# A change to a kernel

A Trainium2 kernel in Tile. Each change is traced through the code before it is run; then its result is given, and at the end why.

## The inputs

From the reference program:

~~~python
D_MODEL = 1024
BATCH = 1
SEQ = 1024
DEPTH = 2
N_A_LAYERS = DEPTH // 2
N_B_LAYERS = DEPTH - N_A_LAYERS
HG_HEADS = 8
HG_DIM = D_MODEL // HG_HEADS
HG_CHUNK = 32
SW_Q_HEADS = 16
SW_KV_HEADS = 4
SW_HEAD_DIM = D_MODEL // SW_Q_HEADS
SW_GROUP = SW_Q_HEADS // SW_KV_HEADS
SW_WINDOW = 128
REL_BUCKETS = 32
REL_MAX_DIST = 128
FFN_DIM = 2816
CONV_WIDTH = 3
ALPHA = (2.0 * DEPTH) ** 0.25
BETA = (8.0 * DEPTH) ** -0.25
LN_EPS = 1e-5
RMS_EPS = 1e-6
kernel_name = "yoco_hgrn2_swa_sink_convffn"
_drawn_inputs = setup_inputs
def setup_inputs(seed: int = 0) -> dict:
    key = jax.random.key(seed)
    ks = jax.random.split(key, 24)
    D, F = D_MODEL, FFN_DIM
    kv_dim = SW_KV_HEADS * SW_HEAD_DIM
    nrm = jax.random.normal
    x = nrm(ks[0], (BATCH, SEQ, D), jnp.float32)
    hgrn_w_in = nrm(ks[1], (N_A_LAYERS, D, 4 * D), jnp.float32) * D ** -0.5
    hgrn_w_in = hgrn_w_in.at[..., 2 * D:3 * D].multiply(BETA)
    hgrn_lb_logits = nrm(ks[2], (N_A_LAYERS + 1, D), jnp.float32) * 0.5
    hgrn_gnorm_w = 1.0 + 0.02 * nrm(ks[3], (N_A_LAYERS, HG_DIM), jnp.float32)
    hgrn_w_out = nrm(ks[4], (N_A_LAYERS, D, D), jnp.float32) * D ** -0.5 * BETA
    swa_w_q = nrm(ks[5], (N_B_LAYERS, D, D), jnp.float32) * D ** -0.5
    swa_sinks = nrm(ks[6], (N_B_LAYERS, SW_Q_HEADS), jnp.float32) * 0.5
    swa_w_out = nrm(ks[7], (N_B_LAYERS, D, D), jnp.float32) * D ** -0.5 * BETA
    shared_w_kv = nrm(ks[8], (D, 2 * kv_dim), jnp.float32) * D ** -0.5
    shared_w_kv = shared_w_kv.at[:, kv_dim:].multiply(BETA)
    rel_bias = nrm(ks[9], (REL_BUCKETS, SW_Q_HEADS), jnp.float32) * 0.5
    ffn_w_in = nrm(ks[10], (DEPTH, D, 2 * F), jnp.float32) * D ** -0.5 * BETA
    ffn_conv_w = nrm(ks[11], (DEPTH, CONV_WIDTH, 2 * F), jnp.float32) * CONV_WIDTH ** -0.5
    ffn_conv_b = nrm(ks[12], (DEPTH, 2 * F), jnp.float32) * 0.02
    ffn_w_out = nrm(ks[13], (DEPTH, F, D), jnp.float32) * F ** -0.5 * BETA
    ln_mix_g = 1.0 + 0.02 * nrm(ks[14], (DEPTH, D), jnp.float32)
    ln_mix_b = 0.02 * nrm(ks[15], (DEPTH, D), jnp.float32)
    ln_ffn_g = 1.0 + 0.02 * nrm(ks[16], (DEPTH, D), jnp.float32)
    ln_ffn_b = 0.02 * nrm(ks[17], (DEPTH, D), jnp.float32)
    return {"x": x, "hgrn_w_in": hgrn_w_in, "hgrn_lb_logits": hgrn_lb_logits,
            "hgrn_gnorm_w": hgrn_gnorm_w, "hgrn_w_out": hgrn_w_out,
            "swa_w_q": swa_w_q, "swa_sinks": swa_sinks, "swa_w_out": swa_w_out,
            "shared_w_kv": shared_w_kv, "rel_bias": rel_bias,
            "ffn_w_in": ffn_w_in, "ffn_conv_w": ffn_conv_w, "ffn_conv_b": ffn_conv_b,
            "ffn_w_out": ffn_w_out, "ln_mix_g": ln_mix_g, "ln_mix_b": ln_mix_b,
            "ln_ffn_g": ln_ffn_g, "ln_ffn_b": ln_ffn_b}
def setup_inputs(seed=0):
    import zlib
    import numpy as np
    out = dict(_drawn_inputs(seed))
    spreads = {}
    factors = {'hgrn_lb_logits': 4.483,
     'hgrn_gnorm_w': 25.717,
     'swa_sinks': 37.944,
     'rel_bias': 4.733,
     'ffn_conv_b': 8.0}
    for name, (base, spread) in spreads.items():
        noise = np.random.default_rng([zlib.crc32(name.encode()), seed]).standard_normal(out[name].shape)
        drawn = base * np.exp(spread * noise) if base else spread * noise
        out[name] = __import__('jax').numpy.asarray(drawn.astype(out[name].dtype))
    for name, factor in factors.items():
        out[name] = (out[name] * factor).astype(out[name].dtype)
    return out
~~~

## The kernel

This version passes the check below. Parts that the changes do not touch are left out, as marked.

~~~python
from contextlib import ExitStack, nullcontext
import numpy as np
import concourse.bass as bass
import concourse.tile as tile
from concourse import mybir
from concourse._compat import with_exitstack
from concourse.masks import make_identity
F32 = mybir.dt.float32
F32R = mybir.dt.float32r
U8 = mybir.dt.uint8
AF = mybir.ActivationFunctionType
ALU = mybir.AluOpType
P = 128
S = 1024
D = 1024
NB = S // P
KC = D // P
BL = 32
NH = 8
FF = 2816
NF = FF // P
ALPHA = float(4.0 ** 0.25)
LN_EPS = 1e-5
RMS_EPS = 1e-6
NEG = -3.0e38
BUCKETS = (list(range(16)) + [16] * 3 + [17] * 2 + [18] * 3 + [19] * 3 + [20] * 4 + [21] * 4
# ... lines 27 to 45 left out
class Order:
    def __init__(self):
        self.t = 0.0
        self.chains = []
    def spawn(self, gen, delay=0.0):
        task = [self.t + delay, gen]
        self.chains.append(task)
        return task
    def step(self, task):
        try:
            wait = next(task[1])
            task[0] = self.t + wait
        except StopIteration:
            task[1] = None
            self.chains.remove(task)
    def tick(self):
        for task in sorted(self.chains, key=lambda k: k[0]):
            if task[0] <= self.t:
                self.step(task)
    def finish(self, tasks):
        for task in tasks:
            while task[1] is not None:
                self.step(task)
@with_exitstack
def trunk(ctx: ExitStack, tc: tile.TileContext, a: dict, out: bass.AP):
    nc = tc.nc
    PS = bass.MemoryType.PSUM
    od = Order()
    EN = mybir.EngineType
    cp = ctx.enter_context(tc.tile_pool(name="cp", bufs=1))
    sm = ctx.enter_context(tc.tile_pool(name="sm", bufs=2))
    mmp = ctx.enter_context(tc.tile_pool(name="mmp", bufs=4, space=PS))
    axp = ctx.enter_context(tc.tile_pool(name="axp", bufs=2, space=PS))
    drp = ctx.enter_context(tc.tile_pool(name="drp", bufs=1, space=bass.MemoryType.DRAM))
    T = cp.tile([P, 2, KC, S], F32R, name="T")
    Y = cp.tile([P, 8, D], F32, name="Y")
    HL = cp.tile([P, 12, 1024], F32R, name="HL")
    ident = cp.tile([P, P], F32, name="ident")
    nhalf = cp.tile([P, 1], F32, name="nhalf")
    par = cp.tile([P, 81], F32, name="par")
    cwt = cp.tile([P, 2, 4, 2 * NF], F32, name="cwt")
    lbt = cp.tile([P, 2, NH], F32, name="lbt")
    msk = cp.tile([P, 7 * BL + P], U8, name="msk")
    h2d = drp.tile([P, 8, D], F32, name="h2d")
    ynd = drp.tile([P, 8, D], F32, name="ynd")
    gd = drp.tile([P, NF, S], F32, name="gd")
    rbd = drp.tile([16, P, 2 * P], F32, name="rbd")
    bsd = [drp.tile([P, FF // 256, 2, D], F32, name=f"bsd{l}") for l in range(2)]
    def psmm():
        return mmp.tile([P, 512], F32, name="psmm")
    def psax():
        return axp.tile([P, 1024], F32, name="psax")
    def urgent():
        return tc.high_priority(offset=300)
    ring = {"hl": 4, "raw": 0}
    tail, place = {}, {}
    def raw_tail(pool):
        tail["raw"] = [pool.tile([P, 1024], F32, name=f"raw{i}") for i in range(3)]
    def hl_at(i):
        return HL[:, 2 * i:2 * i + 2, :]
    def load(loads):
        raw = tail["raw"][ring["raw"] % 3]
        ring["raw"] += 1
        for view, src in loads(raw):
            nc.sync.dma_start(view, src)
        return raw
    def low_part(lo, src, hi, eng):
        make = lambda e: e.tensor_tensor(lo, src, hi.bitcast(F32), op=ALU.subtract)
        if isinstance(eng, list):
            eng.append(lambda: make(nc.vector))
        else:
            return make(eng or nc.vector)
    def split_into(hl, raw, eng=None):
        nc.scalar.copy(hl[:, 0], raw)
        low_part(hl[:, 1], raw, hl[:, 0], eng)
        return hl
    def split_raw(raw, eng=None):
        ring["hl"] += 1
        return split_into(hl_at((ring["hl"] - 1) % 6), raw, eng)
    def unit(loads, eng=None):
        return split_raw(load(loads), eng)
    def col_unit(w, c0, eng=None):
        wv = w.rearrange("(kc p) c -> p kc c", p=P)
        hl = unit(lambda r: [(r.rearrange("p (k c) -> p k c", k=KC), wv[:, :, c0:c0 + P])], eng)
        return hl.rearrange("p h (k c) -> p h k c", k=KC)
    def mm3(ps, st, mv, start, stop, n=512):
        nc.tensor.matmul(ps, st(0), mv(0), start=start, stop=False)
        nc.tensor.matmul(ps, st(0), mv(1), start=False, stop=False)
        nc.tensor.matmul(ps, st(1), mv(0), start=False, stop=stop)
        od.t += 3 * n / 2365.0
    def mm32(ps, lhsT, rhs, start=True, stop=True, cost=0.218, **kw):
        nc.tensor.matmul(ps, lhsT, rhs, start=start, stop=stop, **kw)
        od.t += cost
    def tr(ps, src):
        nc.tensor.transpose(ps, src, ident)
        od.t += 0.109
    def proj_T(hl, half, ps):
        for kc in range(KC):
            mm3(ps, lambda i: hl[:, i, kc, :], lambda i: T[:, i, kc, half * 512:(half + 1) * 512],
                kc == 0, kc == KC - 1)
            od.tick()
    def proj_tok(us, tp, ps):
        for i in range(2):
            for kc in range(KC):
                mm3(ps[:, i * 256:(i + 1) * 256], lambda j: T[:, j, kc, (2 * tp + i) * P:(2 * tp + i + 1) * P],
                    lambda j: us[kc // 4][:, j, kc % 4, :], kc == 0, kc == KC - 1, n=256)
                od.tick()
    def split(hi, lo, src, eng=None):
        nc.scalar.copy(hi, src)
        return low_part(lo, src, hi, eng)
    def split_scaled(hi, lo, src, scale):
        nc.scalar.activation(hi, src, AF.Copy, scale=scale)
        nc.vector.scalar_tensor_tensor(lo, src, scale, hi.bitcast(F32), op0=ALU.mult, op1=ALU.subtract)
    half_stats = {}
    def ln_half(tb, i):
        if tb not in half_stats:
            half_stats[tb] = sm.tile([P, 2, 6], F32, name="st", bufs=8)
        nc.vector.bn_stats(half_stats[tb][:, i, :], Y[:, tb, i * 512:(i + 1) * 512])
    def ln_stats(tb):
        st = half_stats.pop(tb)
        mv = sm.tile([P, 2], F32, name="mv")
        rs = sm.tile([P, 1], F32, name="rs")
        nc.vector.bn_aggr(mv, st)
        nc.vector.tensor_scalar(rs, mv[:, 1:2], 1.0, LN_EPS, op0=ALU.mult, op1=ALU.add)
        nc.gpsimd.tensor_tensor(rs, rs, nhalf, op=ALU.pow)
        return mv, rs
    def ln_normal(tb, on_scalar=False):
        y = Y[:, tb, :]
        mv, rs = ln_stats(tb)
        if on_scalar:
            ms = sm.tile([P, 1], F32, name="ms")
            nc.gpsimd.tensor_scalar(ms, mv[:, 0:1], -1.0, None, op0=ALU.mult)
            nc.gpsimd.tensor_tensor(ms, ms, rs, op=ALU.mult)
            nc.scalar.activation(y, y, AF.Identity, bias=ms, scale=rs)
            return
        for q in range(2):
            yq = y[:, q * 512:(q + 1) * 512]
            nc.vector.tensor_scalar(yq, yq, mv[:, 0:1], rs, op0=ALU.subtract, op1=ALU.mult)
# ... lines 184 to 196 left out
    def ln_mid(tb, gcol, bcol):
        ln_normal(tb)
        yield 11.0 if tb < 4 else 18.0
        hf = place["hf"](tb)
        for q in range(2):
            ln_turn(tb, hf, gcol, bcol, lambda _: psax()[:, :512], 2, (q,))
            if q == 0:
                yield 1.2
        ts = slice(tb * P, (tb + 1) * P)
        split(T[:, 0, :, ts], T[:, 1, :, ts], hf)
    def ln_rows(tbs, rows, wait, spill):
        for tb in tbs:
            for h in range(2):
                y = Y[:, tb, h * 512:(h + 1) * 512]
                for r, op in zip(rows, (ALU.mult, ALU.add)):
                    nc.vector.tensor_tensor(y, y, r[h], op=op)
                if h:
                    nc.sync.dma_start(spill[:, tb, :], Y[:, tb, :])
                yield wait
    def ln_last(tb, rows):
        y = Y[:, tb, :]
        mv, rs = ln_stats(tb)
        n = 1 if tb < NB - 1 else 2
        parts = [slice(h * D // n, (h + 1) * D // n) for h in range(n)]
        for hs in parts:
            nc.vector.scalar_tensor_tensor(y[:, hs], y[:, hs], mv[:, 0:1], rows[0][:, hs],
                                           op0=ALU.subtract, op1=ALU.mult)
        for hs in parts:
            nc.vector.scalar_tensor_tensor(y[:, hs], y[:, hs], rs, rows[1][:, hs], op0=ALU.mult, op1=ALU.add)
            nc.sync.dma_start(out[0, tb * P:(tb + 1) * P, hs], y[:, hs])
    def row_tiles(tiles, g, b):
        for r, v in zip(tiles, (g, b)):
            nc.sync.dma_start(r, bass.AP(tensor=v.tensor, offset=v.offset, ap=[[0, P], [1, D]]))
        return tiles
    def Y_to_T(h0, h1, t0, t1, eng=None):
        ts = slice(t0 * P, t1 * P)
        split(T[:, 0, h0:h1, ts], T[:, 1, h0:h1, ts], Y[:, h0:h1, ts], eng)
    def out_loads(rows, dh, kcs):
        return lambda r: [(r.rearrange("p (k c) -> p k c", c=512)[p0:p0 + n, i, :], src[:, dh * 512:(dh + 1) * 512])
                          for i, kc in enumerate(kcs) for p0, n, src in rows(kc)]
    def out_unit(rows, u, eng=None):
        hl = unit(out_loads(rows, 0, (2 * u, 2 * u + 1)), eng)
        return [hl[:, :, :512], hl[:, :, 512:]]
    def out_late(us, rows, u, TX):
        raw = load(out_loads(rows, 1, (2 * u, 2 * u + 1)))
        place = TX[:, u // 2].rearrange("p h k n -> p (h k n)")[:, u % 2 * 2048:(u % 2 + 1) * 2048]
        pair = place.rearrange("p (b h n) -> p h b n", b=2, h=2)
        split(pair[:, 0], pair[:, 1], raw.rearrange("p (b n) -> p b n", b=2))
        for b in range(2):
            us.append(place[:, b * 1024:(b + 1) * 1024].rearrange("p (h n) -> p h n", h=2))
    def out_part(ps, us, tb, kcs, first=0, last=KC - 1):
        for kc in kcs:
            mm3(ps, lambda j: T[:, j, kc, tb * P:(tb + 1) * P], lambda j: us[kc][:, j, :], kc == first, kc == last)
            od.tick()
# ... lines 251 to 254 left out
        for tb, ps in enumerate(begun):
# ... lines 256 to 281 left out
    def piece(j):
        t = HL[:, j, :] if j < 12 else tail["R"][:, j - 12, :]
        return t.rearrange("p (h n) -> p h n", h=2)
    class Up:
        def __init__(self, l, pool, rx):
            self.l, self.rx = l, rx
            self.wv = a["ffn_w_in"][l].rearrange("(kc p) c -> p kc c", p=P)
            self.TX = pool.tile([P, 3, 2, 4, 512], F32R, name="TX")
            self.W, self.raw, self.pieces = {}, {}, 0
# ... lines 291 to 319 left out
        def weights(self, fc):
            self.weight_load(fc)
            self.weight_sums(fc)
# ... lines 323 to 339 left out
        def weight_sums(self, fc):
            blocks, r1, r2 = self.raw.pop(fc)
            b11, b21, b12, b22 = r1[:, 0], r1[:, 1], r2[:, 0], r2[:, 1]
            ws = self.W[fc]
            split(ws[6][:, :512], ws[6][:, 512:], b22)
            tt(b11, b12, b11, op=sub)
            tt(b12, b22, b12, op=sub)
            tt(b22, b22, b11, op=sub)
            tt(b21, b21, b22, op=sub)
            split(blocks(1, 0), blocks(1, 1), r1)
            split(blocks(2, 0), blocks(2, 1), r2)
        def product(self, p, fc, ps):
            TX = self.TX
# ... lines 353 to 429 left out
    class Down:
        H = NF // 2
        ORDER = [1, 2, 5, 6, 7, 3, 4]
        def __init__(self, l, raw):
            self.last = l == 1
            self.w, self.sums, self.tasks, self.ahead = a["ffn_w_out"][l], bsd[l], [], []
            self.raw = list(raw)
        def begin(self, pool, banks):
            self.banks = banks
            self.R = pool.tile([P, 2, self.H, 512], F32, name="R")
            n = len(self.ahead) % 3
            self.raw = self.raw[:3 - n] + [pool.tile([P, 1024], F32, name="rd")] + self.raw[3 - n:]
        def block_a(self, dst, k, ar, ac):
            nc.sync.dma_start(dst, gd[:, ac * self.H + k, ar * 512:(ar + 1) * 512])
        def block_b(self, dst, k, br, bc):
            f0 = (br * self.H + k) * P
            nc.sync.dma_start(dst, self.w[f0:f0 + P, bc * 512:(bc + 1) * 512])
        def sum_b(self, dst, k, t):
            i, j = {1: (0, 0), 3: (0, 1), 4: (1, 0), 2: (1, 1)}[t]
            nc.sync.dma_start(dst, self.sums[:, k, i, j * 512:(j + 1) * 512])
        def operands(self, i, k):
            p = self.ORDER[i]
            R = self.R[:, :, k, :] if i > 1 else None
# ... lines 453 to 540 left out
            def shift(tb, r, op):
                if r is rows[0]:
                    nc.sync.dma_start(Y[:, tb, :], ynd[:, tb, :])
                tt(Y[:, tb, :], Y[:, tb, :], r, op=op)
# ... lines 545 to 554 left out
        def free_rows(self, j):
            return self.R[:, 0, 2 * j:2 * j + 2, :].rearrange("p a n -> p (a n)")
# ... lines 557 to 559 left out
    hgrn_pool = tc.tile_pool(name="hp", bufs=1, reuse_waits="tile")
    with tc.tile_pool(name="t", bufs=1, reuse_waits="tile") as raws, hgrn_pool as hp:
        raw_tail(raws)
        def ig_load(h, u):
            return load(lambda r: [(r.rearrange("p (k g c) -> p k g c", k=4, g=2)[:, :, g, :],
                                    w_iv[:, 4 * u:4 * u + 4, (2 + g) * D + h * P:(2 + g) * D + (h + 1) * P])
                                   for g in range(2)])
        def ig_split(raw, eng=None):
            return split_raw(raw, eng).rearrange("p h (k c) -> p h k c", k=4)
        def qf_load(h, g):
            c0 = g * D + h * P
            return load(lambda r: [(r.rearrange("p (k c) -> p k c", k=KC), w_iv[:, :, c0:c0 + P])])
        def qf_split(raw):
            return split_raw(raw).rearrange("p h (k c) -> p h k c", k=KC)
        VG = {}
        def ig_block(h, us, tp):
            if tp == 0:
                VG[h] = (hp.tile([P, NB, P], F32, name="V"), hp.tile([P, NB, P], F32, name="G"))
            V, G = VG[h]
            ps = psmm()
            proj_tok(us, tp, ps)
            pv = ps.rearrange("p (t g c) -> p t g c", t=2, g=2)
            ts = slice(2 * tp, 2 * tp + 2)
            nc.scalar.copy(V[:, ts, :], pv[:, :, 0, :])
            act = nc.scalar.activation(G[:, ts, :], pv[:, :, 1, :], AF.Sigmoid)
            return act, nc.vector.tensor_tensor(G[:, ts, :], G[:, ts, :], pv[:, :, 1, :], op=ALU.mult)
        nc.gpsimd.memset(nhalf, -0.5)
        make_identity(nc, ident)
        one = hp.tile([P, P], F32, name="one")
        nc.gpsimd.memset(one, 1.0)
        A = hp.tile([P, NB, P], F32, name="A")
        nc.gpsimd.memset(A, 0.0)
        Ab = hp.tile([P, NB, BL], F32, name="Ab")
        nc.gpsimd.memset(Ab, 0.0)
        with tc.tile_pool(name="ep", bufs=1, reuse_waits="tile") as ep:
            pr = ep.tile([81, P], F32, name="pr")
            def x_load(tb):
                nc.sync.dma_start(Y[:, tb, :], x[tb * P:(tb + 1) * P, :])
            def x_block(tb):
                ps = psax()
                for kc in range(KC):
                    tr(ps[:, kc * P:(kc + 1) * P], Y[:, tb, kc * P:(kc + 1) * P])
                ts = slice(tb * P, (tb + 1) * P)
                split(T[:, 0, :, ts], T[:, 1, :, ts], ps.rearrange("p (k t) -> p k t", k=KC))
            def x_pair(tb):
                yield 0.0
                x_block(tb)
                yield 0.5
                x_block(tb + 1)
            warm = sm.tile([P, 1], F32, name="warm")
            mf = hp.tile([P, 7 * BL + P], F32, name="kd")
            with tc.manual_schedule(engines={EN.PE, EN.SP, EN.Activation, EN.DVE}):
                for i, n in enumerate(("hgrn_lb_logits", "ln_mix_g", "ln_mix_b", "ln_ffn_g", "ln_ffn_b")):
                    nc.scalar.dma_start(pr[16 * i:16 * (i + 1), :], a[n].rearrange("r (k p) -> (r k) p", p=P))
                nc.scalar.dma_start(pr[80:81, :], a["hgrn_gnorm_w"])
# ... lines 615 to 634 left out
                nc.sync.dma_start(mf, a["masks"])
            for tp in range(1, NB // 2 - 1):
                ahead = od.spawn(x_pair(2 * tp + 2), 2.0)
                ig_block(0, us, tp)
                od.finish([ahead])
            nc.vector.tensor_copy(msk, mf)
# ... lines 641 to 643 left out
            lm = ep.tile([P, NH], F32, name="lm")
            le = ep.tile([P, 2, NH], F32, name="le")
# ... lines 646 to 654 left out
        def conv_params():
            yield 360.0
            for l in range(2):
                for k in range(2):
                    cr = hp.tile([88, P], F32, name="cr", bufs=2)
                    for j in range(2):
                        q = 2 * k + j
                        src = a["ffn_conv_w"][l, q] if q < 3 else a["ffn_conv_b"][l]
                        nc.scalar.dma_start(cr[44 * j:44 * (j + 1), :], src.rearrange("(c p) -> c p", p=P))
                    ps = psmm()
                    nc.tensor.transpose(ps[:, :88], cr, ident[:88, :88])
                    nc.vector.tensor_copy(cwt[:, l, 2 * k:2 * k + 2, :],
                                          ps[:, :88].rearrange("p (a b) -> p a b", a=2))
                    yield 0.0
            rb = hp.tile([32, 16], F32, name="rb")
            nc.scalar.dma_start(rb, a["rel_bias"])
            oh = hp.tile([32, 2 * P], F32, name="oh")
            nc.scalar.dma_start(oh, a["onehot"])
            yield 0.0
            ps = psmm()
            nc.tensor.matmul(ps[:16, :2 * P], rb, oh, start=True, stop=True)
            rl = hp.tile([16, 2 * P], F32, name="rl")
            nc.vector.tensor_copy(rl, ps[:16, :2 * P])
            nc.scalar.dma_start(rbd, rl.unsqueeze(1).to_broadcast([16, P, 2 * P]))
        params = od.spawn(conv_params())
        def qf(h, weights):
            qs = hp.tile([P, S], F32, name="qs")
            fg = hp.tile([P, S], F32, name="fg")
            kp = hp.tile([P, S], F32, name="kp")
            for half in range(2):
                ts = slice(half * 512, (half + 1) * 512)
                ps = psmm()
                proj_T(weights["f"], half, ps)
                nc.scalar.activation(fg[:, ts], ps, AF.Sigmoid)
                act = nc.scalar.activation(fg[:, ts], fg[:, ts], AF.Identity, bias=lbt[:, 0, h:h + 1],
                                           scale=lbt[:, 1, h:h + 1])
                nc.scalar.activation(kp[:, ts], fg[:, ts], AF.Identity, bias=one[:, 0:1], scale=-1.0)
                yield act, None
                ps = psmm()
                proj_T(weights["q"], half, ps)
                act = nc.scalar.activation(qs[:, ts], ps, AF.Sigmoid)
                yield act, nc.vector.tensor_tensor(qs[:, ts], qs[:, ts], ps, op=ALU.mult)
            weights["out"] = qs, fg, kp
        def recur(h, qs, fg, kp):
            qp = hp.tile([P, S], F32, name="qp")
            tot = hp.tile([P, S], F32, name="tot")
            def column_sums(ps, r, n):
                rv = r.rearrange("p (c b t) -> p c b t", b=P // BL, t=n)
                for b in range(P // BL):
                    mm32(ps[b * BL:(b + 1) * BL], one[:, :BL], rv[:, :, b, :], cost=ps.shape[1] / 2400.0,
                         tile_position=(0, b * BL))
            def place(dst, mi, src, view=lambda t: t):
                mask = view(msk[:, mi * BL:(mi + 1) * BL])
                return nc.vector.copy_predicated(dst, mask.unsqueeze(1).to_broadcast(list(dst.shape)), src)
            def scores(mi):
                ps = psax()
                pv = ps[:, :NB * BL].rearrange("p (c t) -> p c t", c=NB)
                for c in range(NB):
                    for b in range(P // BL):
                        o, bs = b * BL, slice(c * P + b * BL, c * P + (b + 1) * BL)
                        mm32(pv[o:o + BL, c, :], kp[:, bs], qp[:, bs], cost=0.03, tile_position=(0, o))
                return lambda: place(Ab, mi, pv)
            level = [fg, 0]
            def update(i):
                m = 1 << i
                nb = S // (2 * m)
                Tm, off = level
                qv = qp.rearrange("p (b u m) -> p b u m", u=2, m=m)
                kv = kp.rearrange("p (b u m) -> p b u m", u=2, m=m)
                tv = Tm[:, off:off + 2 * nb].rearrange("p (b u) -> p b u", u=2)
                nc.vector.tensor_tensor(qv[:, :, 1, :], qv[:, :, 1, :],
                                        tv[:, :, 0:1].to_broadcast([P, nb, m]), op=ALU.mult)
                (nc.gpsimd if i else nc.vector).tensor_tensor(kv[:, :, 0, :], kv[:, :, 0, :],
                                        tv[:, :, 1:2].to_broadcast([P, nb, m]), op=ALU.mult)
                noff = 0 if i == 0 else off + 2 * nb
                last = nc.vector.tensor_tensor(tot[:, noff:noff + nb], tv[:, :, 0], tv[:, :, 1], op=ALU.mult)
                level[:] = tot, noff
                return last
            yield 0.0
            r0 = hp.tile([P, S], F32, name="St")
            nc.vector.tensor_tensor(r0, qs, kp, op=ALU.mult)
            nc.vector.tensor_tensor(qp, qs, fg, op=ALU.mult)
            r1 = hp.tile([P, S // 2], F32, name="kd")
            nc.vector.tensor_tensor(r1, kp[:, 0::2], qp[:, 1::2], op=ALU.mult)
            update(0)
            r2 = hp.tile([P, 2, S // 4, 2], F32, name="og")
# ... lines 741 to 757 left out
            for i in range(2, 7):
# ... lines 759 to 761 left out
                else:
                    ps = psax()
                    pv = ps.rearrange("p (c t) -> p c t", c=NB)
                    for c in range(NB):
                        for b in range(P // (2 * m)):
                            t = c * P + 2 * m * b + m
                            for o in range(2 * m * b, 2 * m * b + m, BL):
                                mm32(ps[o:o + BL, t:t + m], kp[:, c * P + o:c * P + o + BL], qp[:, t:t + m],
                                     cost=0.03 * m / BL, tile_position=(0, o))
                    def put():
                        for b in range(P // (2 * m)):
                            o = 2 * m * b
                            nc.scalar.copy(A[o:o + m, :, o + m:o + 2 * m], pv[o:o + m, :, o + m:o + 2 * m])
                last = update(i)
                between(put() or last, 2)
                if i == 4:
                    for b in range(P // BL):
                        bs = slice(b * BL, (b + 1) * BL)
                        nc.scalar.copy(A[bs, :, bs], Ab[bs])
                yield 2.2
# ... lines 782 to 786 left out
            kd = hp.tile([P, S], F32, name="kd")
            nc.scalar.copy(kd, ps)
            yield 2.2
            V, G = VG[h]
# ... lines 791 to 794 left out
            St = hp.tile([P, NB, P], F32, name="St")
# ... lines 796 to 809 left out
            og = hp.tile([P, NB, P], F32, name="og")
            ss = sm.tile([P, NB], F32, name="ss")
            pv = ps.rearrange("p (c t) -> p c t", c=NB)
            for c in range(NB):
                nc.scalar.activation(og[:, c, :], pv[:, c, :], AF.Square, accum_out=ss[:, c:c + 1])
            nc.gpsimd.tensor_scalar(ss, ss, 1.0 / P, RMS_EPS, op0=ALU.mult, op1=ALU.add)
            nc.gpsimd.tensor_tensor(ss, ss, nhalf.to_broadcast([P, NB]), op=ALU.pow)
            nc.vector.tensor_tensor(og, pv, G, op=ALU.mult)
            between(nc.vector.tensor_tensor(og, og, ss.unsqueeze(2).to_broadcast([P, NB, P]), op=ALU.mult), 4)
            values_done[0] = h
            yield 8.0
            ps = psax()
            for c in range(NB):
                tr(ps[:, c * P:(c + 1) * P], og[:, c, :])
            if h < NH - 1:
                nc.scalar.activation(Y[:, h, :], ps, AF.Copy, scale=par[:, 80:81])
# ... lines 826 to 830 left out
        lead = [0, 3, 2, 2, 2, 2, 1, 1]
        begins = [4] + [8 * h + lead[h] for h in range(1, NH)]
        busy = {s for c in begins for s in (c - 1, c)}
        free, loads, sums, stores = {r: 0 for r in (0, 2, 4, 6)}, {}, {}, {}
        for i in range(2 * pairs):
            for s in range(8 * NH):
                for r in free:
                    at = next(n for n in range(s + 2, 9 * NH) if n not in busy and n not in sums)
                    if s not in loads and free[r] <= s and at + 1 <= begins[r] + 4:
                        break
# ... lines 841 to 843 left out
            loads[s], sums[at], stores[at + 1], free[r] = (i, r), (i, r), (i, r), at + 2
        slot_no = [-1]
        anchor, pending = {}, []
        def between(inst, n):
            with tc.issue_after(inst.ins):
                while pending and n:
                    pending.pop(0)()
                    n -= 1
        def slot_begin():
            slot_no[0] += 1
            n = slot_no[0]
            if n in stores:
                i, r = stores[n]
                nc.sync.dma_start(bsd[i // pairs][:, i % pairs, :, :], Y[:, r:r + 2, :])
            if n in loads:
                i, r = loads[n]
                for k in range(2):
                    row = (k * pairs + i % pairs) * P
                    nc.sync.dma_start(Y[:, r + k, :], a["ffn_w_out"][i // pairs][row:row + P, :])
            if n in sums:
                r = sums[n][1]
                blocks = Y[:, r:r + 2, :].rearrange("p a (b n) -> p a b n", b=2)
                (b11, b12), (b21, b22) = [(blocks[:, k, 0], blocks[:, k, 1]) for k in range(2)]
                for x, y, z in ((b11, b12, b11), (b12, b22, b12), (b22, b22, b11), (b21, b21, b22)):
                    pending.append(lambda x=x, y=y, z=z: tt(x, y, z, op=sub))
        def slot_end(act, dve, *makes):
            anchor["act"], anchor["dve"] = act, dve or anchor.get("dve", act)
            with tc.issue_after(anchor["act"].ins), tc.issue_after(anchor["dve"].ins):
                for make in makes:
                    make()
                while pending:
                    pending.pop(0)()
# ... lines 876 to 879 left out
        def out_split(raw):
            hl = split_raw(raw)
            out_us.extend([hl[:, :, :512], hl[:, :, 512:]])
        with tc.manual_schedule(engines={EN.PE, EN.SP}):
            w = {g: qf_split(raw) for g, raw in (("f", rawf), ("q", rawq))}
            nw, nraw = {}, {g: qf_load(1, k) for k, g in ((1, "f"), (0, "q"))}
            make_w = [lambda g=g: nw.update({g: qf_split(nraw[g])}) for g in "fq"]
            steps = qf(0, w)
            for k in range(4):
                slot_begin()
                slot_end(*next(steps), *(make_w[k - 1:k] if k else ()))
            for _ in steps:
                pass
            task = od.spawn(recur(0, *w["out"]))
            w = nw
            for h in range(1, NH):
                us, nw = [], {}
                raws = [ig_load(h, u) for u in range(2)]
                make_ig = [lambda u=u: us.append(ig_split(raws[u])) for u in range(2)]
                steps = qf(h, w)
                for make in ((), make_ig[:1], make_ig[1:], ()):
                    slot_begin()
                    slot_end(*next(steps), *make)
                for _ in steps:
                    pass
                if h < NH - 1:
# ... lines 906 to 910 left out
                for tp in range(NB // 2):
# ... lines 912 to 915 left out
                    slot_end(*ig_block(h, us, tp), *(make_w[tp - 1:tp] if tp else ()))
# ... lines 917 to 922 left out
        us = out_us
# ... lines 924 to 929 left out
        ps = psax()
# ... lines 931 to 934 left out
    def ffn(l, begun, us, rows, resid, gcol, bcol, end_rows, ln):
        with tc.tile_pool(name=f"t{l}", bufs=1, reuse_waits="tile") as pool:
            tail["R"] = pool.tile([P, 3, 1024], F32R, name="HT")
            tail["raw"] = [pool.tile([P, 1024], F32, name=f"rx{i}") for i in range(3)]
            down = Down(l, tail["raw"])
            with tc.tile_pool(name=f"u{l}", bufs=1, reuse_waits="tile") as pu:
# ... lines 941 to 943 left out
            with tc.tile_pool(name=f"d{l}", bufs=1, reuse_waits="tile") as pd:
# ... lines 945 to 947 left out
    def ln_next(tb, down):
        return ln_mid(tb, 48, 64)
    lns = ffn(0, begun, us, rows1, lambda tb: x[tb * P:(tb + 1) * P, :], 16, 32, None, ln_next)
    with (tc.tile_pool(name="ta", bufs=1, reuse_waits="tile") as raws,
          tc.tile_pool(name="at", bufs=1, reuse_waits="tile") as at):
        raw_tail(raws)
        Kh = at.tile([P, 2, 2, S], F32R, name="Kh")
        tri = at.tile([P, 2, P], F32, name="tri")
        nc.scalar.dma_start(tri, a["tri"])
        sk = at.tile([P, 16], F32, name="sk")
        nc.scalar.dma_start(sk, bass.AP(tensor=a["swa_sinks"].tensor, offset=0, ap=[[0, P], [1, 16]]))
        place["hf"] = lambda tb: at.tile([P, KC, P], F32, name="q", bufs=3)
        rows = []
        for v in (a["ln_ffn_g"][0], a["ln_ffn_b"][0]):
            rows.append([at.tile([P, 512], F32, name="X", bufs=4) for _ in range(2)])
# ... lines 963 to 967 left out
        Kl = at.tile([P, 2, S], F32R, name="Kl")
        Vt = at.tile([P, NB, 256], F32, name="Vt")
# ... lines 970 to 978 left out
        def k_part(half):
            ts = slice(half * 512, (half + 1) * 512)
            for c in range(2):
                ps = psmm()
                proj_T(khl[c], half, ps)
                heads = [(slice(64 * e, 64 * e + 64), slice(64 - 64 * e, 128 - 64 * e)) for e in range(2)]
                for e, (es, os) in enumerate(heads):
                    nc.scalar.copy(Kh[es, c, e, ts], ps[es])
                    nc.scalar.copy(Kh[os, c, e, ts], ps[es])
                for e, (es, os) in enumerate(heads):
                    nc.vector.tensor_tensor(Kl[es, c, ts], ps[es], Kh[es, c, e, ts].bitcast(F32), op=ALU.subtract)
        nsk = at.tile([P, 16], F32, name="nsk")
        nc.gpsimd.tensor_scalar(nsk, sk, -1.0, None, op0=ALU.mult)
        def v_part(tp):
            ps = psmm()
            proj_tok(uv, tp, ps)
            nc.scalar.copy(Vt[:, 2 * tp:2 * tp + 2, :], ps.rearrange("p (a b) -> p a b", a=2))
        wq = a["swa_w_q"][0].rearrange("(kc p) (h e) -> p kc h e", p=P, e=64)
        W0 = at.tile([P, 2, 4, P], F32, name="W0")
        bfs = {}
        def bias_load(c):
            pp, r = divmod(c, 4)
            bfs[c] = at.tile([P, 2, P], F32, name="bf", bufs=3)
            nc.sync.dma_start(bfs[c], bass.AP(tensor=rbd.tensor, offset=rbd.offset + (8 * pp + r) * 2 * P * P + P - 1,
                                              ap=[[2 * P - 1, P], [8 * P * P, 2], [1, P]]))
        lows = []
        def q_unit(c):
            bias_load(c)
            pp, r = divmod(c, 4)
            ring["hl"] = (2, 3, 4, 5, 0, 1, 4, 5)[c]
            hl = unit(lambda t: [(t.rearrange("p (k g e) -> p k g e", k=KC, g=2)[:, :, g, :],
                                  wq[:, :, 8 * pp + 4 * g + r, :]) for g in range(2)], lows)
            return hl.rearrange("p h (k c) -> p h k c", k=KC)
        def q_proj(hl):
            qs, done = [], []
            yield qs, done
            for half in range(2):
                q = at.tile([P, 2, 512], F32R, name="q", bufs=3)
# ... lines 1017 to 1026 left out
        def q_split(q, ps):
            heads = [(slice(64 * e, 64 * e + 64), slice(64 - 64 * e, 128 - 64 * e)) for e in range(2)]
            for e, (es, os) in enumerate(heads):
                nc.scalar.activation(q[es, e, :], ps[es], AF.Copy, scale=0.125)
            for e, (es, os) in enumerate(heads):
                nc.vector.scalar_tensor_tensor(q[os, e, :], ps[es], 0.125, q[es, e, :].bitcast(F32),
                                               op0=ALU.mult, op1=ALU.subtract)
        def attend(c, bp, q):
            pp, r = divmod(c, 4)
            ps = psax()
            pv = ps.rearrange("p (e j s) -> p e j s", e=2, j=2)
            for jj in range(2):
                j = 2 * bp + jj
                lo = P if j == 0 else 0
                qs, ks = slice((j % 4) * P, (j % 4 + 1) * P), slice((j - 1) * P + lo, (j + 1) * P)
                for e in range(2):
                    nc.tensor.matmul(pv[:, e, jj, lo:], q[bp // 2][:, e, qs], Kh[:, pp, e, ks], start=True, stop=False)
                for e in range(2):
                    es = slice(64 * e, 64 * e + 64)
                    nc.tensor.matmul(pv[:, e, jj, lo:], q[bp // 2][es, e, qs], Kl[es, pp, ks], start=False, stop=True)
            X = at.tile([P, 2, 2, P], F32, name="X", bufs=4)
            nc.scalar.copy(X, pv[:, :, :, P:])
            yield
            j0 = 1 if bp == 0 else 0
# ... lines 1051 to 1059 left out
            nm = sm.tile([P, 2, 2], F32, name="nm")
            se = sm.tile([P, 2, 2], F32, name="se")
            dn = sm.tile([P, 2, 2], F32, name="dn")
# ... lines 1063 to 1081 left out
            W = W0 if bp % 2 else Y[:, NB - 1, :].rearrange("p (k g s) -> p k g s", k=2, g=4)
# ... lines 1083 to 1102 left out
        def rows2(k):
            pp, r = divmod(k, 4)
            return [(64 * e, 64, wo2[(8 * pp + 4 * e + r) * 64:(8 * pp + 4 * e + r + 1) * 64, :]) for e in range(2)]
# ... lines 1106 to 1125 left out
        def make_lows():
            while lows:
                lows.pop(0)()
        flight = []
        with tc.manual_schedule(engines={EN.PE, EN.Activation, EN.DVE, EN.Pool}):
# ... lines 1131 to 1151 left out
            nc.scalar.activation(sm.tile([P, 1], F32, name="warm"), nhalf, AF.Exp)
# ... lines 1153 to 1213 left out
    def ln_end(tb, down):
        ln_last(tb, [down.free_rows(j) for j in range(2)])
    ffn(1, begun, us, rows2, lambda tb: h2d[:, tb, :], 24, 40, (a["ln_ffn_g"][1], a["ln_ffn_b"][1]), ln_end)
_INS = ["x", "hgrn_w_in", "hgrn_lb_logits", "hgrn_gnorm_w", "hgrn_w_out", "swa_w_q", "swa_sinks", "swa_w_out",
        "shared_w_kv", "rel_bias", "ffn_w_in", "ffn_conv_w", "ffn_conv_b", "ffn_w_out",
        "ln_mix_g", "ln_mix_b", "ln_ffn_g", "ln_ffn_b"]
def build(arrays):
    import concourse.bacc as bacc
    nc = bacc.Bacc("TRN2", target_bir_lowering=False, num_devices=1, dynamic_dma_scratch_size=1024)
    aps = {n: nc.dram_tensor(f"in_{n}_dram", v.shape, mybir.dt.from_np(v.dtype), kind="ExternalInput").ap()
           for n, v in arrays.items()}
    out = nc.dram_tensor("out_0_dram", (1, S, D), F32, kind="ExternalOutput").ap()
    with tile.TileContext(nc) as tc, tc.manual_schedule(engines={mybir.EngineType.PE}):
        trunk(tc, aps, out)
    return nc
def kernel(**inputs):
    from concourse.bass_utils import run_bass_kernel_spmd
    arrays = {n: np.ascontiguousarray(inputs[n]) for n in _INS}
    arrays.update(constant_arrays())
    nc = build(arrays)
    r = run_bass_kernel_spmd(nc, [{f"in_{n}_dram": v for n, v in arrays.items()}], core_ids=[0])
    return r.results[0]["out_0_dram"]
~~~

## The check

Each version is built for the chip and then run in the instruction-level simulator with its race detector on. The run must end, and the outputs must be finite and agree with the reference within bounds. A version can fail by a data race, a semaphore race, a deadlock, NaN or inf, wrong values, a read of memory that it has not written, or a refusal by the build. The simulator fills memory that was never written with NaN and refuses most reads of bytes that still belong to an earlier tile. Tile gives a tile its slot at its first write; tiles of one tag take their slots in the order in which the code first writes them, while other ready work may be reordered; a deadlock over slots is found when the kernel is built. The race detector takes semaphore waits and drains, with what follows from them, as order. Queue order serves between TensorE's matmuls and transposes, except in the row-tile case below; on another engine it does not order a compute instruction's write after an earlier compute instruction's read, whatever the distance. It also counts as data races, when nothing orders them, two engines on one PSUM bank and 32-partition quadrant, reads included; two matmuls from different row tiles of one tiling mode into one bank and quadrant; and two Pool instructions in which different Q7 cores both read or both write the same 16 partitions, the cores being counted from each operand's start partition. A wait on an engine's compute instruction covers its earlier compute instructions. Most reads of SBUF or PSUM bytes last written under another tensor's name are refused, padding included.

## Change 1, to the kernel above

~~~diff
--- before.py
+++ after.py
@@ -574,15 +574,15 @@
         VG = {}
         def ig_block(h, us, tp):
             if tp == 0:
-                VG[h] = (hp.tile([P, NB, P], F32, name="V"), hp.tile([P, NB, P], F32, name="G"))
+                VG[h] = (hp.tile([P, NB, P], F32, name="V", bufs=2), hp.tile([P, NB, P], F32, name="G", bufs=2))
             V, G = VG[h]
             ps = psmm()
             proj_tok(us, tp, ps)
             pv = ps.rearrange("p (t g c) -> p t g c", t=2, g=2)
             ts = slice(2 * tp, 2 * tp + 2)
+            nc.scalar.activation(G[:, ts, :], pv[:, :, 1, :], AF.Sigmoid)
             nc.scalar.copy(V[:, ts, :], pv[:, :, 0, :])
-            act = nc.scalar.activation(G[:, ts, :], pv[:, :, 1, :], AF.Sigmoid)
-            return act, nc.vector.tensor_tensor(G[:, ts, :], G[:, ts, :], pv[:, :, 1, :], op=ALU.mult)
+            nc.vector.tensor_tensor(G[:, ts, :], G[:, ts, :], pv[:, :, 1, :], op=ALU.mult)
         nc.gpsimd.memset(nhalf, -0.5)
         make_identity(nc, ident)
         one = hp.tile([P, P], F32, name="one")
@@ -609,9 +609,6 @@
             warm = sm.tile([P, 1], F32, name="warm")
             mf = hp.tile([P, 7 * BL + P], F32, name="kd")
             with tc.manual_schedule(engines={EN.PE, EN.SP, EN.Activation, EN.DVE}):
-                for i, n in enumerate(("hgrn_lb_logits", "ln_mix_g", "ln_mix_b", "ln_ffn_g", "ln_ffn_b")):
-                    nc.scalar.dma_start(pr[16 * i:16 * (i + 1), :], a[n].rearrange("r (k p) -> (r k) p", p=P))
-                nc.scalar.dma_start(pr[80:81, :], a["hgrn_gnorm_w"])
                 nc.scalar.copy(warm, nhalf)
                 x_load(0)
                 raw0 = ig_load(0, 0)
@@ -632,6 +629,9 @@
                 for tb in range(6, NB):
                     x_load(tb)
                 rawq = qf_load(0, 0)
+                for i, n in enumerate(("hgrn_lb_logits", "ln_mix_g", "ln_mix_b", "ln_ffn_g", "ln_ffn_b")):
+                    nc.sync.dma_start(pr[16 * i:16 * (i + 1), :], a[n].rearrange("r (k p) -> (r k) p", p=P))
+                nc.sync.dma_start(pr[80:81, :], a["hgrn_gnorm_w"])
                 nc.sync.dma_start(mf, a["masks"])
             for tp in range(1, NB // 2 - 1):
                 ahead = od.spawn(x_pair(2 * tp + 2), 2.0)
@@ -655,45 +655,50 @@
         def conv_params():
             yield 360.0
             for l in range(2):
+                crs = []
                 for k in range(2):
-                    cr = hp.tile([88, P], F32, name="cr", bufs=2)
+                    crs.append(hp.tile([88, P], F32, name="cr", bufs=2))
                     for j in range(2):
                         q = 2 * k + j
                         src = a["ffn_conv_w"][l, q] if q < 3 else a["ffn_conv_b"][l]
-                        nc.scalar.dma_start(cr[44 * j:44 * (j + 1), :], src.rearrange("(c p) -> c p", p=P))
+                        nc.scalar.dma_start(crs[k][44 * j:44 * (j + 1), :], src.rearrange("(c p) -> c p", p=P))
+                yield 10.0
+                for k, cr in enumerate(crs):
                     ps = psmm()
                     nc.tensor.transpose(ps[:, :88], cr, ident[:88, :88])
                     nc.vector.tensor_copy(cwt[:, l, 2 * k:2 * k + 2, :],
                                           ps[:, :88].rearrange("p (a b) -> p a b", a=2))
-                    yield 0.0
+                    yield 3.0
             rb = hp.tile([32, 16], F32, name="rb")
             nc.scalar.dma_start(rb, a["rel_bias"])
             oh = hp.tile([32, 2 * P], F32, name="oh")
             nc.scalar.dma_start(oh, a["onehot"])
-            yield 0.0
+            yield 10.0
             ps = psmm()
             nc.tensor.matmul(ps[:16, :2 * P], rb, oh, start=True, stop=True)
             rl = hp.tile([16, 2 * P], F32, name="rl")
             nc.vector.tensor_copy(rl, ps[:16, :2 * P])
+            yield 3.0
             nc.scalar.dma_start(rbd, rl.unsqueeze(1).to_broadcast([16, P, 2 * P]))
         params = od.spawn(conv_params())
         def qf(h, weights):
             qs = hp.tile([P, S], F32, name="qs")
             fg = hp.tile([P, S], F32, name="fg")
-            kp = hp.tile([P, S], F32, name="kp")
+            kp = hp.tile([P, S], F32, name="kp", bufs=2)
             for half in range(2):
                 ts = slice(half * 512, (half + 1) * 512)
                 ps = psmm()
                 proj_T(weights["f"], half, ps)
                 nc.scalar.activation(fg[:, ts], ps, AF.Sigmoid)
-                act = nc.scalar.activation(fg[:, ts], fg[:, ts], AF.Identity, bias=lbt[:, 0, h:h + 1],
-                                           scale=lbt[:, 1, h:h + 1])
+                nc.scalar.activation(fg[:, ts], fg[:, ts], AF.Identity, bias=lbt[:, 0, h:h + 1],
+                                     scale=lbt[:, 1, h:h + 1])
                 nc.scalar.activation(kp[:, ts], fg[:, ts], AF.Identity, bias=one[:, 0:1], scale=-1.0)
-                yield act, None
+                yield
                 ps = psmm()
                 proj_T(weights["q"], half, ps)
-                act = nc.scalar.activation(qs[:, ts], ps, AF.Sigmoid)
-                yield act, nc.vector.tensor_tensor(qs[:, ts], qs[:, ts], ps, op=ALU.mult)
+                nc.scalar.activation(qs[:, ts], ps, AF.Sigmoid)
+                nc.vector.tensor_tensor(qs[:, ts], qs[:, ts], ps, op=ALU.mult)
+                yield
             weights["out"] = qs, fg, kp
         def recur(h, qs, fg, kp):
             qp = hp.tile([P, S], F32, name="qp")
@@ -705,7 +710,7 @@
                          tile_position=(0, b * BL))
             def place(dst, mi, src, view=lambda t: t):
                 mask = view(msk[:, mi * BL:(mi + 1) * BL])
-                return nc.vector.copy_predicated(dst, mask.unsqueeze(1).to_broadcast(list(dst.shape)), src)
+                nc.vector.copy_predicated(dst, mask.unsqueeze(1).to_broadcast(list(dst.shape)), src)
             def scores(mi):
                 ps = psax()
                 pv = ps[:, :NB * BL].rearrange("p (c t) -> p c t", c=NB)
@@ -727,9 +732,8 @@
                 (nc.gpsimd if i else nc.vector).tensor_tensor(kv[:, :, 0, :], kv[:, :, 0, :],
                                         tv[:, :, 1:2].to_broadcast([P, nb, m]), op=ALU.mult)
                 noff = 0 if i == 0 else off + 2 * nb
-                last = nc.vector.tensor_tensor(tot[:, noff:noff + nb], tv[:, :, 0], tv[:, :, 1], op=ALU.mult)
+                nc.vector.tensor_tensor(tot[:, noff:noff + nb], tv[:, :, 0], tv[:, :, 1], op=ALU.mult)
                 level[:] = tot, noff
-                return last
             yield 0.0
             r0 = hp.tile([P, S], F32, name="St")
             nc.vector.tensor_tensor(r0, qs, kp, op=ALU.mult)
@@ -772,8 +776,9 @@
                         for b in range(P // (2 * m)):
                             o = 2 * m * b
                             nc.scalar.copy(A[o:o + m, :, o + m:o + 2 * m], pv[o:o + m, :, o + m:o + 2 * m])
-                last = update(i)
-                between(put() or last, 2)
+                update(i)
+                put()
+                between(2)
                 if i == 4:
                     for b in range(P // BL):
                         bs = slice(b * BL, (b + 1) * BL)
@@ -815,9 +820,11 @@
             nc.gpsimd.tensor_scalar(ss, ss, 1.0 / P, RMS_EPS, op0=ALU.mult, op1=ALU.add)
             nc.gpsimd.tensor_tensor(ss, ss, nhalf.to_broadcast([P, NB]), op=ALU.pow)
             nc.vector.tensor_tensor(og, pv, G, op=ALU.mult)
-            between(nc.vector.tensor_tensor(og, og, ss.unsqueeze(2).to_broadcast([P, NB, P]), op=ALU.mult), 4)
             values_done[0] = h
-            yield 8.0
+            between(4)
+            yield 5.0
+            nc.vector.tensor_tensor(og, og, ss.unsqueeze(2).to_broadcast([P, NB, P]), op=ALU.mult)
+            yield 3.0
             ps = psax()
             for c in range(NB):
                 tr(ps[:, c * P:(c + 1) * P], og[:, c, :])
@@ -830,25 +837,26 @@
         pairs = FF // 256
         lead = [0, 3, 2, 2, 2, 2, 1, 1]
         begins = [4] + [8 * h + lead[h] for h in range(1, NH)]
-        busy = {s for c in begins for s in (c - 1, c)}
+        busy = {s for c in begins for s in (c - 1,)}
         free, loads, sums, stores = {r: 0 for r in (0, 2, 4, 6)}, {}, {}, {}
         for i in range(2 * pairs):
             for s in range(8 * NH):
                 for r in free:
                     at = next(n for n in range(s + 2, 9 * NH) if n not in busy and n not in sums)
-                    if s not in loads and free[r] <= s and at + 1 <= begins[r] + 4:
+                    if s not in loads and free[r] <= s and at + 2 <= begins[r] + 5:
                         break
                 else:
                     continue
                 break
-            loads[s], sums[at], stores[at + 1], free[r] = (i, r), (i, r), (i, r), at + 2
+            else:
+                raise ValueError("no slot for a unit")
+            loads[s], sums[at], stores[at + 2], free[r] = (i, r), (i, r), (i, r), at + 3
         slot_no = [-1]
-        anchor, pending = {}, []
-        def between(inst, n):
-            with tc.issue_after(inst.ins):
-                while pending and n:
-                    pending.pop(0)()
-                    n -= 1
+        pending = []
+        def between(n):
+            while pending and n:
+                pending.pop(0)()
+                n -= 1
         def slot_begin():
             slot_no[0] += 1
             n = slot_no[0]
@@ -866,13 +874,10 @@
                 (b11, b12), (b21, b22) = [(blocks[:, k, 0], blocks[:, k, 1]) for k in range(2)]
                 for x, y, z in ((b11, b12, b11), (b12, b22, b12), (b22, b22, b11), (b21, b21, b22)):
                     pending.append(lambda x=x, y=y, z=z: tt(x, y, z, op=sub))
-        def slot_end(act, dve, *makes):
-            anchor["act"], anchor["dve"] = act, dve or anchor.get("dve", act)
-            with tc.issue_after(anchor["act"].ins), tc.issue_after(anchor["dve"].ins):
-                for make in makes:
-                    make()
-                while pending:
-                    pending.pop(0)()
+        def slot_end(*makes):
+            for make in makes:
+                make()
+            between(4)
         values_done = [-1]
         wo = a["hgrn_w_out"][0]
         rows1 = lambda k: [(0, P, wo[k * P:(k + 1) * P, :])]
@@ -880,14 +885,15 @@
         def out_split(raw):
             hl = split_raw(raw)
             out_us.extend([hl[:, :, :512], hl[:, :, 512:]])
-        with tc.manual_schedule(engines={EN.PE, EN.SP}):
+        with tc.manual_schedule(engines={EN.PE, EN.SP, EN.Activation, EN.DVE, EN.Pool}):
             w = {g: qf_split(raw) for g, raw in (("f", rawf), ("q", rawq))}
             nw, nraw = {}, {g: qf_load(1, k) for k, g in ((1, "f"), (0, "q"))}
             make_w = [lambda g=g: nw.update({g: qf_split(nraw[g])}) for g in "fq"]
             steps = qf(0, w)
             for k in range(4):
                 slot_begin()
-                slot_end(*next(steps), *(make_w[k - 1:k] if k else ()))
+                next(steps)
+                slot_end(*(make_w[k - 1:k] if k else ()))
             for _ in steps:
                 pass
             task = od.spawn(recur(0, *w["out"]))
@@ -899,7 +905,8 @@
                 steps = qf(h, w)
                 for make in ((), make_ig[:1], make_ig[1:], ()):
                     slot_begin()
-                    slot_end(*next(steps), *make)
+                    next(steps)
+                    slot_end(*make)
                 for _ in steps:
                     pass
                 if h < NH - 1:
@@ -913,7 +920,8 @@
                         od.finish([task])
                         task = od.spawn(recur(h, *w["out"]))
                     slot_begin()
-                    slot_end(*ig_block(h, us, tp), *(make_w[tp - 1:tp] if tp else ()))
+                    ig_block(h, us, tp)
+                    slot_end(*(make_w[tp - 1:tp] if tp else ()))
                 w = nw
         od.finish([params])
         for half in range(2):
@@ -1035,15 +1043,15 @@
             pp, r = divmod(c, 4)
             ps = psax()
             pv = ps.rearrange("p (e j s) -> p e j s", e=2, j=2)
-            for jj in range(2):
-                j = 2 * bp + jj
-                lo = P if j == 0 else 0
-                qs, ks = slice((j % 4) * P, (j % 4 + 1) * P), slice((j - 1) * P + lo, (j + 1) * P)
-                for e in range(2):
-                    nc.tensor.matmul(pv[:, e, jj, lo:], q[bp // 2][:, e, qs], Kh[:, pp, e, ks], start=True, stop=False)
-                for e in range(2):
-                    es = slice(64 * e, 64 * e + 64)
-                    nc.tensor.matmul(pv[:, e, jj, lo:], q[bp // 2][es, e, qs], Kl[es, pp, ks], start=False, stop=True)
+            for low in range(2):
+                for jj in range(2):
+                    j = 2 * bp + jj
+                    lo = P if j == 0 else 0
+                    qs, ks = slice((j % 4) * P, (j % 4 + 1) * P), slice((j - 1) * P + lo, (j + 1) * P)
+                    for e in range(2):
+                        es = slice(64 * e, 64 * e + 64) if low else slice(0, P)
+                        nc.tensor.matmul(pv[:, e, jj, lo:], q[bp // 2][es, e, qs],
+                                         Kl[es, pp, ks] if low else Kh[:, pp, e, ks], start=not low and jj == 0, stop=bool(low) and jj == 1)
             X = at.tile([P, 2, 2, P], F32, name="X", bufs=4)
             nc.scalar.copy(X, pv[:, :, :, P:])
             yield
~~~

### Trace

1. Hunks in order.
 - `V`, `G` get `bufs=2` in `hp`; `ig_block` emits Sigmoid before the V copy and returns nothing.
 - The six `pr` DMAs move from the scalar queue to the sync queue, before the `mf` load.
 - `conv_params` loads both `cr` tiles of a layer first, with longer yields; the `rbd` store comes after another yield.
 - `kp` gets `bufs=2`; `qf` yields nothing.
 - `place`, `update` lose their returns; `between(2)` has no anchor; the `og` multiply by `ss` moves behind `yield 5.0`.
 - The Y-slot planner has a smaller `busy`, the store at `at + 2`, free at `at + 3`, and a `raise`.
 - `between` and `slot_end` drop `issue_after`; the main region also fixes the order of Activation, DVE and Pool.
 - `attend` orders matmuls high parts first, with `start` only for `jj == 0` and `stop` only at the end, in the two banks of a `psax`.

2. Space. `cp`: T 65536, Y 32768, HL 49152, ident 512, nhalf 32, par 352 padded, cwt 1408, lbt 64, msk 352: 150176. `t`: 12288. `hp` before: eleven 4096 tags (V, G, A, kd, qs, fg, kp, qp, tot, St, og) are 45056; one 512, Ab 1024, cr 1024, rb 64, oh 1024, rl 1024 make 49728. The change adds 3 x 4096 = 12288, giving 62016. Printed `sm` tags are about 1024 and `ep` about 608. The sum is 226112. The Trainium skill's SBUF page gives 224 KiB active less the descriptor scratch; with `dynamic_dma_scratch_size=1024` that is 228352. About 2240 bytes remain for hidden small tiles. It fits on the printed lines.

3. `pr`: is it read before the moved DMAs? The DMAs still stand in the first manual block, before `mf`. `par` is needed by `lm` and `le`, whose tiles are made after the `msk` copy. The transpose of `pr` is on a hidden line, and nothing printed reads `pr` above the new place. All 81 rows (5 x 16 + 1) are still written. Tile adds the wait.

4. Slots with three more engines in code order. A deadlock needs a tile whose first write stands before the last access of the tile it replaces. `fg(h+1)` has one slot: its first write follows a `proj_T` with eight ticks. For `recur(0)`, spawned just before slot 4, tick 1 reaches `yield 0.0`, and tick 2 emits `r0`, `qp` and `update(0)`, after which `level` is `tot`. So `qs` and `fg` are finished before `fg(1)` is written. `kp(h+1)` is written in `qf(h+1)`; `recur(h-1)` was ended by `od.finish([task])` when `recur(h)` was spawned, in head h's gate slots. Only `kp(h)` is live, so two slots suffice. `V(h)` comes while `V(h-1)` may still be read and `V(h-2)` is finished: two suffice. `cr`: two per layer, both transposed before layer 1 allocates. `rl` is written once and its later DMA stays in the same generator, ended by `od.finish([params])`.

5. `og` and `ss`: `values_done[0] = h` now precedes the multiply by `ss`. The moved multiply reads only `og` and `ss`, not V, G or PSUM. It stands before the transposes. The next writer of tag `og` is `r2` of the next `recur`, after this task is finished. `ss` has two slots and one use per head. This closes.

6. Planner by hand. `begins` = 4, 11, 18, 26, 34, 42, 49, 57; `busy` = 3, 10, 17, 25, 33, 41, 48, 56. Deadlines `at <= begins[r] + 3`: r0 7, r2 21, r4 37, r6 52. Units as (load, r, at): (0,0,2), (1,2,4), (2,4,5), (3,6,6), (5,0,7), (7,2,9), (8,4,11), (9,6,12), (12,2,14), (14,4,16), (15,6,18), (17,2,19), (19,4,21), (21,6,23), (24,4,26), (26,6,28), (29,4,31), (31,6,34), (34,4,36), (37,6,39), (42,6,44), (47,6,49). That is 22 units = 2 x 11, so the `raise` is not met. The slots run are 4 + 7 x 8 = 60; the last store is in slot 51.

7. Do the sums precede their store? At most one unit enters `pending` per slot (four items) and `between(4)` at the slot's end drains four, so nothing is left at `at + 2`. The next load of the buffer is at `at + 3` or later in code. Removing `issue_after` removes only placement; the data waits are Tile's.

8. Does a head output overwrite a unit? The tight case is the fifth: r0, store in slot 9, while `recur(0)` begins before slot 4. It writes `Y[:, 0, :]` as its last step. Five slots pass, each 8 x 3 x 512 / 2365 = 5.2, about 26 units. Printed waits of `recur` are 5 x 2.2 + 2.2 + 5 + 3 = 21.2, each rounded up to a tick, plus the waits on hidden lines for levels 0 and 1 and the state stage. The spawn distance to the next head is 7 slots, 36 units. A crossing would need almost no hidden waits. Other last stores fall at `begins` + 3, + 4 and + 2. The question stays slightly open because `recur` is partly left out, but no printed line makes it fail.

9. `attend`. `pv` has e stride 512 columns, one bank per e; `jj` picks half a bank. Trip low 0, jj 0: `start=True` clears bank e's bits and writes `[lo:256]`. jj 1: `start=False`; its bits are clear, so it overwrites, as the Trainium skill's PSUM page states for a clear bit. Low 1: both halves have bits set, so both add. At bp 0, jj 0 has `lo = 128`; columns 0 to 127 stay unwritten, as X reads only `P:` and `j0 = 1` selects past them. Does the missing `stop` on jj 0 matter? The same page says that `last_mm` has no effect, and each bank still ends with a stop.

10. Row tiles: in low 1, e 0 uses rows 0 to 63 into bank 0 and e 1 rows 64 to 127 into bank 1. No bank gets two row tiles of the 64-row mode. Operands keep their shapes: `q[0:P, e, qs]` with `Kh[:, pp, e, ks]`, and `q[es]` with `Kl[es]`, on equal partitions.

11. Dropped returns: `put()` is now called plainly, and `next(steps)` ignores the value. Every printed caller of `between` and `slot_end` uses the new form, and `anchor` has no printed reader. The swapped Sigmoid and V copy read disjoint columns of a bank on one engine, and the DVE multiply still depends on the Sigmoid.

12. Weighing. No certain fault was found. The riskiest new access is the store of `Y[:, 0:2]` in slot 9 against the write of head 0. The printed waits of 21.2 plus the hidden stages cover it in all likelihood. The space margin of about 2 KiB comes second. The forecast is a pass.

Verdict before the run: it passes the check (chance of passing: 80 in 100).

### Result

The version passed the check. It also gave the right result on a Trainium2 chip.

## Why change 1 passed

A near version deadlocked:

~~~text
DeadlockException: Deadlock detected!
Tile kp_598 (needed by I-639, InstActivation from kernel.py::695) is waiting for a slot of tag 'kp' (without tag= or offset=, a tile's tag is its name) of pool 'hp' (bufs=1); all of that tag's slots are held by kp_466.
If the tiles on a line above must be live at the same time, raise bufs= for their tag or give some of them another tag.
  line 1239, in kernel: nc = build(arrays)
  line 1232, in build: with tile.TileContext(nc) as tc, tc.manual_schedule(engines={mybir.EngineType.PE}):
~~~

From that version to this one:

~~~diff
--- before.py
+++ after.py
@@ -575,5 +575,5 @@
         def ig_block(h, us, tp):
             if tp == 0:
-                VG[h] = (hp.tile([P, NB, P], F32, name="V"), hp.tile([P, NB, P], F32, name="G"))
+                VG[h] = (hp.tile([P, NB, P], F32, name="V", bufs=2), hp.tile([P, NB, P], F32, name="G", bufs=2))
             V, G = VG[h]
             ps = psmm()
@@ -685,5 +685,5 @@
             qs = hp.tile([P, S], F32, name="qs")
             fg = hp.tile([P, S], F32, name="fg")
-            kp = hp.tile([P, S], F32, name="kp")
+            kp = hp.tile([P, S], F32, name="kp", bufs=2)
             for half in range(2):
                 ts = slice(half * 512, (half + 1) * 512)
@@ -838,5 +838,5 @@
         lead = [0, 3, 2, 2, 2, 2, 1, 1]
         begins = [4] + [8 * h + lead[h] for h in range(1, NH)]
-        busy = {s for c in begins for s in (c - 1, c)}
+        busy = {s for c in begins for s in (c - 1,)}
         free, loads, sums, stores = {r: 0 for r in (0, 2, 4, 6)}, {}, {}, {}
         for i in range(2 * pairs):
@@ -844,9 +844,11 @@
                 for r in free:
                     at = next(n for n in range(s + 2, 9 * NH) if n not in busy and n not in sums)
-                    if s not in loads and free[r] <= s and at + 2 <= begins[r] + 4:
+                    if s not in loads and free[r] <= s and at + 2 <= begins[r] + 5:
                         break
                 else:
                     continue
                 break
+            else:
+                raise ValueError("no slot for a unit")
             loads[s], sums[at], stores[at + 2], free[r] = (i, r), (i, r), (i, r), at + 3
         slot_no = [-1]
~~~

The place most exposed was the `kp` tag. The main region now reads `tc.manual_schedule(engines={EN.PE, EN.SP, EN.Activation, EN.DVE, EN.Pool})`, so ScalarE, VectorE and Pool instructions keep code order. `qf(h+1)` writes its `kp` by `nc.scalar.activation(kp[:, ts], fg[:, ts], AF.Identity, bias=one[:, 0:1], scale=-1.0)` while `recur(h)`, a task advanced by ticks, still has reads of `kp(h)` to emit.

With one slot, that write waits for reads which stand later in code. The near version's message says so: `kp_598`, needed by I-639, an InstActivation, waits for tag `kp` with `bufs=1`, held by `kp_466`. Likely these are head 1's and head 0's tiles. In the kernel before the change only PE and SP were fixed there, so the ScalarE write could likely be placed after the remaining reads.

`kp = hp.tile([P, S], F32, name="kp", bufs=2)` supplies the second slot. `recur(h-1)` is ended by `od.finish([task])` before `recur(h)` is spawned, so only `kp(h)` is live when `kp(h+1)` is first written.

The rule, a first write waits until a slot's holder is released, comes from the message and the check's text. `V` and `G` with `bufs=2` guard the same pattern; that one slot would fail there is not run.

The trace in hindsight. Step 4 decided it: it matched the first write of `kp(h+1)` with the live `kp(h)` and counted two slots. Step 2's printed figures recount correctly: 65536 + 32768 + 49152 + 512 + 32 + 352 + 1408 + 64 + 352 gives 150176, and 150176 + 12288 + 62016 + 1024 + 608 gives 226112. The space total rested on guessed `sm` tags, and step 8 on hidden waits of `recur`. The pass settles both doubts for the simulator, and the chip run gave the right result. Step 6's 22 units and last store in slot 51 recount correctly.

To carry over. When a region newly fixes the order of the engines that write and read a tile, check for each tag whether its next first write stands in code before the last read of the tile in its slot, and count `bufs` accordingly.
